# A change to a kernel

A Trainium2 kernel in Tile. Each change is traced through the code before it is run; then its result is given, and at the end why.

## The inputs

From the reference program:

~~~python
D_MODEL = 1024
BATCH = 1
SEQ = 256
DEPTH = 2
ATTN_WIDTH = D_MODEL // 2
ATTN_HEAD_DIM = 64
ATTN_HEADS = ATTN_WIDTH // ATTN_HEAD_DIM
MOBA_BLOCK = 256
MOBA_TOPK = 3
Q_CHUNK = 128
SSD_INNER = D_MODEL // 2
SSD_HEAD_DIM = 64
SSD_HEADS = SSD_INNER // SSD_HEAD_DIM
SSD_GROUPS = 2
SSD_STATE = 128
SSD_CONV = 4
SSD_CHUNK = 256
SSD_CONV_CH = SSD_INNER + 2 * SSD_GROUPS * SSD_STATE
IN_COLS = 3 * ATTN_WIDTH + SSD_INNER + SSD_CONV_CH + SSD_HEADS
MIX_WIDTH = ATTN_WIDTH + SSD_INNER
CONF_KERNEL = 31
FFN_HIDDEN = -(-8 * D_MODEL // (3 * 256)) * 256
N_EVEN = (DEPTH + 1) // 2
N_ODD = DEPTH // 2
DN_ALPHA = (2 * DEPTH) ** 0.25
DN_BETA = (8 * DEPTH) ** -0.25
LN_EPS = 1e-5
RMS_EPS = 1e-5
kernel_name = 'moba_mamba2_conformer_deepnorm_hybrid'
_first_inputs = setup_inputs
_narrow_inputs = setup_inputs
~~~

The reference program's inputs, by name, type and shape:

~~~text
x: float32 [1, 256, 1024]
mix_w_in: float32 [1, 1024, 3080]
ssd_conv_w: float32 [1, 4, 1024]
ssd_conv_b: float32 [1, 1024]
ssd_dt_bias: float32 [1, 8]
ssd_a_log: float32 [1, 8]
ssd_d: float32 [1, 8]
ssd_norm_w: float32 [1, 512]
mix_w_out: float32 [1, 1024, 1024]
conv_w_pw1: float32 [1, 1024, 2048]
conv_b_pw1: float32 [1, 2048]
conv_dw_w: float32 [1, 31, 1024]
conv_dw_b: float32 [1, 1024]
conv_ln_g: float32 [1, 1024]
conv_ln_b: float32 [1, 1024]
conv_w_pw2: float32 [1, 1024, 1024]
conv_b_pw2: float32 [1, 1024]
ffn_w_gate: float32 [2, 1024, 2816]
ffn_w_up: float32 [2, 1024, 2816]
ffn_w_down: float32 [2, 2816, 1024]
ln_mix_g: float32 [2, 1024]
ln_mix_b: float32 [2, 1024]
ln_ffn_g: float32 [2, 1024]
ln_ffn_b: float32 [2, 1024]
~~~

## The kernel

This version passes the check below. Parts that the changes do not touch are left out, as marked.

~~~python
from contextlib import ExitStack, contextmanager
import numpy as np
import concourse.bass as bass
import concourse.tile as tile
from concourse import mybir
from concourse.masks import make_identity
from concourse._compat import with_exitstack
F32 = mybir.dt.float32
F32R = mybir.dt.float32r
AF = mybir.ActivationFunctionType
ALU = mybir.AluOpType
AX = mybir.AxisListType
PSUM = bass.MemoryType.PSUM
P = 128
S = 256
D = 1024
KT = D // P
HID = 2816
NJ = HID // P
CONF = 31
PAD = CONF - 1
ALPHA = 4.0 ** 0.25
EPS = 1e-5
NEG = -1e30
C_CW, C_CB, C_DS, C_NW, C_BPW, C_DW, C_DB, C_LG, C_LB, C_DQ = (
    0, 32, 40, 44, 48, 64, 312, 320, 328, 336)
R_SSD, NSSD, R_LN, R_BP2 = 0, 16, 16, 16 + 8 * 1024
N_IN, N_OUT, N_FFN, N_PW1, N_PW2 = 12, 4, 33, 8, 4
NCHUNK = N_IN + N_OUT + 2 * N_FFN + N_PW1 + N_PW2
RING = 5
RAW = 3
NX = 3
FIRST = 2
WARM = 7
HALVES = [(0, 1024), (1024, 2048)]
START = [(0, 512), (512, 1024), (1024, 1536), (1536, 2048)]
QUADS = [5, 4, 4, 5, 4, 5, 5, 5]
POOL_T = [7, 7, 6, 7, 6, 3, 4, 3]
LAG = 4
HALVED = 1
HS_BUFS, HP_BUFS, AP_BUFS = 3, 7, 4
PATIENCE = dict(PE=0, ACT=200, DVE=150, GP=60, SP=200)
AHEAD = 400
NPRM = C_DQ + 4 * sum(QUADS)
class Pools:
    def __init__(self, tc):
        self.tc, self.ring, self.first, self.closed = tc, {}, {}, []
        self.live = {}
    @contextmanager
    def pool(self, name, bufs=1, **kw):
        with self.tc.tile_pool(name=name, bufs=bufs, **kw) as p:
            yield Pool(self, p, name, bufs)
        self.closed += self.live.pop(name, [])
class Pool:
    def __init__(self, rec, pool, name, bufs):
        self.rec, self.pool, self.name, self.bufs = rec, pool, name, bufs
        self.after = list(rec.closed)
    def tile(self, shape, dtype, name, tag=None, bufs=None):
        kw = {k: v for k, v in (("tag", tag), ("bufs", bufs)) if v is not None}
        t = self.pool.tile(shape, dtype, name=name, **kw)
        n = t.tensor.name
        self.rec.ring[n] = ((self.name, tag or n), bufs or self.bufs, self.after)
        self.rec.live.setdefault(self.name, []).append(n)
        return t
def issue_order(tc, nc, pools):
    PE, ACT, DVE, GP, SP = (getattr(mybir.EngineType, n)
                            for n in ("PE", "Activation", "DVE", "Pool", "SP"))
    trace = nc.cur_bb.bb.instructions
    fixed = ("TilePoolBoundary", "TileManualSchedule")
    ins = [i for i in trace if str(i.opcode) not in fixed]
    def aps(xs):
        out = []
        for a in xs:
            b = getattr(a, "bass_ap", None)
            if b is not None:
                out.append(b)
        return out
    def region(b):
# ... lines 79 to 83 left out
        for s, n in reversed(ap[1:]):
            m = 0
            if s == 0:
                continue
            for k in range(n):
                m |= mask << (k * s)
            mask = m
        return t.name, p0, p0 + ap[0][1], mask << f0
    def in_dram(b):
        return pools.ring.get(b.tensor.name, ((None, None),))[0][0] == "dram"
    def free(b):
        n = 1
        for s, c in list(b.ap)[1:]:
            n *= c
        return n
    def in_psum(b):
        return pools.ring.get(b.tensor.name, ((None, None),))[0][0] in ("pacc", "pgu", "pms")
    def cost(i):
        o, r = aps(i.outs), aps(i.ins)
        op = str(i.opcode)
        if "Register" in op:
            return 50
        n = max([free(b) for b in o] + [free(b) for b in r if i.engine in (DVE,)])
        if i.engine == PE:
            if o and o[0].ap[0][1] < P and region(o[0])[1] > 0:
# ... lines 109 to 117 left out
        if i.engine == DVE:
# ... lines 119 to 121 left out
            return n * 1.042 + 69 + 61 * ptr
        if i.engine == GP:
            if op != "TensorTensor":
                return 1.04 * n + 60 if op != "TensorScalarPtr" else 260 + 3.33 * n if n > 4 else 180
            return 2.1 * n + 149 + (370 if n < 8 else 0)
        return 600
    eng = [i.engine for i in ins]
    cst = [cost(i) for i in ins]
    N = len(ins)
    deps = [dict() for _ in range(N)]
    acc = {}
    users = {}
    rings = {}
    dma_n = [0] * N
    for k, i in enumerate(ins):
        w = aps(i.outs)
        r = aps(i.ins)
        for b, wr in [(b, False) for b in r] + [(b, True) for b in w]:
            nm = b.tensor.name
            if nm not in pools.ring:
                dma_n[k] = max(dma_n[k], free(b) * b.ap[0][1])
                continue
            if eng[k] == SP:
                dma_n[k] = max(dma_n[k], free(b) * b.ap[0][1])
            p0, p1, m = (0, 128, 1) if in_psum(b) or in_dram(b) else region(b)[1:]
            if nm not in acc:
                acc[nm] = []
                key, bufs, after = pools.ring[nm]
                rings.setdefault(key, []).append(nm)
                for a in after:
                    for u in users.get(a, ()):
                        deps[k][u] = 1
            elif users[nm][0] != k:
                deps[k].setdefault(users[nm][0], 0)
            keep = []
            for e in acc[nm]:
                j, ewr, q0, q1, em = e
                hit = j != k and p0 < q1 and q0 < p1 and (em & m)
                same = eng[j] == PE and eng[k] == PE and wr and ewr and j != k
                if (wr or ewr) and (hit or same):
                    deps[k][j] = 1
                if not (wr and hit and p0 <= q0 and q1 <= p1 and em & ~m == 0):
                    keep.append(e)
            keep.append((k, wr, p0, p1, m))
            acc[nm] = keep
            users.setdefault(nm, []).append(k)
    for e in (GP, DVE):
        mine, mv = [], None
        for k, i in enumerate(ins):
            if eng[k] != e:
                continue
            if "Register" in str(i.opcode):
                for j in mine:
                    deps[k][j] = 1
                mv = k
            elif mv is not None:
                deps[k][mv] = 1
            mine.append(k)
    before = []
    for k in range(N):
        if eng[k] == PE:
            before.append(k)
        elif eng[k] == SP and len(before) > AHEAD:
            deps[k].setdefault(before[-1 - AHEAD], 0)
    last, group, prev = None, [], []
    func = [None] * N
    NAME = {PE: "PE", ACT: "ACT", DVE: "DVE", GP: "GP", SP: "SP"}
    for k, i in enumerate(ins):
        if eng[k] != ACT:
            continue
        f = str(getattr(i, "func", "")).split(".")[-1]
        if f not in ("Silu", "Exp", "Sigmoid"):
            continue
        func[k] = f
        if f != last:
            prev, group, last = group, [], f
        for j in prev:
            deps[k][j] = 0
        group.append(k)
    users = {t: sorted(set(u)) for t, u in users.items()}
    LAT = {PE: 205, ACT: 140, DVE: 145, GP: 95, SP: 900}
    PAIR = {(PE, PE): 0, (PE, GP): 290, (ACT, PE): 160, (ACT, GP): 182, (DVE, DVE): 118,
            (DVE, GP): 173, (GP, GP): 130}
    def lat(j, k):
        return PAIR.get((eng[j], eng[k]), LAT[eng[j]])
    succ = [[] for _ in range(N)]
    for k in range(N):
        for j in deps[k]:
            succ[j].append(k)
    dur = [max(c, d * 4 / 360.0) if eng[k] == SP else c for k, (c, d) in enumerate(zip(cst, dma_n))]
    tail = [0.0] * N
    heirs = [[] for _ in range(N)]
    for ts in rings.values():
        for a, b in zip(ts, ts[pools.ring[ts[0]][1]:]):
            for k in users[a]:
                if k < users[b][0]:
                    heirs[k].append(users[b][0])
    nxt = None
    for k in reversed(range(N)):
# ... lines 221 to 223 left out
        for s in heirs[k]:
            t = max(t, tail[s] + LAT[eng[k]])
        if eng[k] == PE:
            if nxt is not None:
                t = max(t, tail[nxt])
# ... lines 229 to 231 left out
    ring_pos, ring_live = {}, {}
    tile_left = {t: len(u) for t, u in users.items()}
    tiles_of = [[] for _ in range(N)]
    for t, u in users.items():
# ... lines 236 to 262 left out
    def slot_time(k):
        t0 = 0.0
        for t in tiles_of[k]:
            if users[t][0] == k:
                key = pools.ring[t][0]
                if rings[key][ring_pos[key]] != t or not frees[key]:
                    return None
                t0 = max(t0, min(frees[key]))
        return t0
    done = 0
    while done < N:
# ... lines 274 to 304 left out
        else:
# ... lines 306 to 312 left out
            elif e == GP:
                ov = max(0.0, min(st + d, dve[1]) - max(st, dve[0]))
                if ov > 0:
                    clock[DVE] += 0.5 * ov if d > 600 else 0
                    d = max(d + 0.1 * ov, dve[1] + 100 - st if d < 600 else 0)
                gp_from = st
            end = clock[e] = st + d
        order[e].append(k)
        done += 1
        for t in tiles_of[k]:
            key = pools.ring[t][0]
            if users[t][0] == k:
                frees[key].remove(min(frees[key]))
# ... lines 326 to 329 left out
        for s in succ[k]:
            left[s] -= 1
            avail[s] = max(avail[s], end + lat(k, s) if deps[s][k] else st)
            if left[s] == 0:
                ready[eng[s]].append(s)
    where = {}
    for k in sorted(range(N), key=lambda k: (start[k], k)):
        where[k] = len(where)
    seq = sorted(range(N), key=lambda k: where[k])
    pool_of = {}
    for t in users:
        pool_of.setdefault(pools.ring[t][0][0], []).append(min(where[k] for k in users[t]))
    marks = []
    later = [i for i in trace if str(i.opcode) in fixed]
    at = N
    for i in reversed(later):
        if str(i.opcode) == "TilePoolBoundary" and "op=alloc" in str(i):
            name = str(i).split("pool=")[1].split()[0]
            at = min([at] + pool_of.get(name, []))
        if "Begin" in str(i):
# ... lines 350 to 352 left out
    new, m = [], 0
    for n, k in enumerate(seq):
        while m < len(marks) and marks[m][0] <= n:
            new.append(marks[m][1])
            m += 1
        new.append(ins[k])
    new += [x[1] for x in marks[m:]]
    assert len(new) == len(trace)
    trace[:] = new
    return {ins[k].name: (start[k], dur[k]) for k in range(N)}
class Flow:
    def __init__(self, nc, pool, w):
        self.nc, self.pool, self.w = nc, pool, w
        self.raw, self.parts = [], []
        self.steps = 0
        self.todo = [(i, c) for i in range(NCHUNK) for c in (START if i == 0 else HALVES)]
        self.pos = 0
        self.done = 0
        self.tasks = []
        self.ready = set()
    def load(self, c=(0, 2048)):
        if c[0] == 0:
            i = len(self.raw)
            self.raw.append(self.pool.tile([P, 2048], F32, name=f"wr{i}", tag="wr", bufs=RAW))
        self.nc.sync.dma_start(self.raw[-1][:, slice(*c)], self.w[len(self.raw) - 1][:, slice(*c)])
    def split(self):
        nc = self.nc
        i, c = self.todo[self.steps]
        self.steps += 1
        if c[0] == 0:
            while len(self.raw) < min(i + RAW, NCHUNK):
                self.load()
            self.parts.append(
                (self.pool.tile([P, 2048], F32R, name=f"wh{i}", tag="wh", bufs=RING),
                 self.pool.tile([P, 2048], F32R, name=f"wl{i}", tag="wl", bufs=RING)))
        sl = slice(*c)
        hi, lo = self.parts[i]
        nc.scalar.activation(hi[:, sl], self.raw[i][:, sl], AF.Copy)
        nc.vector.tensor_sub(lo[:, sl], self.raw[i][:, sl], hi[:, sl])
    def may_split(self):
        return self.steps < len(self.todo) and self.todo[self.steps][0] < self.done + RING
    def next(self):
        i = self.pos
        self.pos += 1
        while self.steps < len(self.todo) and self.todo[self.steps][0] <= i:
            self.split()
        return self.parts[i]
    def free(self, n=1):
        self.done += n
    def add(self, gen, delay=0):
        self.tasks.append([gen, delay])
    def step(self):
        for t in list(self.tasks):
            if t[1] > 0:
                t[1] -= 1
                continue
            try:
                next(t[0])
            except StopIteration:
                self.tasks.remove(t)
    def tick(self):
        if self.may_split():
            self.split()
        self.step()
    def drain(self):
        while self.tasks:
            self.step()
    def until(self, *names):
        while not set(names) <= self.ready:
            self.step()
@with_exitstack
def trunk(ctx: ExitStack, tc: tile.TileContext, pools, w, prm, rows, x, xt, out):
    nc = tc.nc
    act, vec, pe, pool = nc.scalar, nc.vector, nc.tensor, nc.gpsimd
    cp = ctx.enter_context(pools.pool(name="cp", bufs=1))
    wp = ctx.enter_context(pools.pool(name="wp", bufs=1))
    pacc = ctx.enter_context(pools.pool(name="pacc", bufs=4, space=PSUM))
    pgu = ctx.enter_context(pools.pool(name="pgu", bufs=2, space=PSUM))
    pms = ctx.enter_context(pools.pool(name="pms", bufs=2, space=PSUM))
    dram = ctx.enter_context(pools.pool(name="dram", bufs=3, space=bass.MemoryType.DRAM))
    flow = Flow(nc, wp, w)
    tick = flow.tick
    def acc_bank(name):
        return pacc.tile([P, 512], F32, name=name, tag="acc")
    def acc4(n):
        return [[acc_bank(f"{n}{t}{f}") for f in range(2)] for t in range(2)]
    def misc(name):
        return pms.tile([P, 512], F32, name=name, tag="misc")
    def gu(name):
        return pgu.tile([P, 512], F32, name=name, tag="gu")
    def mm3(o, lh, ll, rh, rl, start, stop):
        pe.matmul(o, lh, rh, start=start, stop=False)
        pe.matmul(o, lh, rl, start=False, stop=False)
        pe.matmul(o, ll, rh, start=False, stop=stop)
    def half(t):
        return slice(t * P, (t + 1) * P)
    def cols(f):
        return slice(f * 512, (f + 1) * 512)
    xh = cp.tile([P, KT, S], F32R, name="xh")
    xl = cp.tile([P, KT, S], F32R, name="xl")
    xtok = cp.tile([P, 2, D], F32, name="xtok")
    prmt = cp.tile([P, C_DQ], F32, name="prmt")
    ident = cp.tile([P, P], F32, name="ident")
    make_identity(nc, ident)
    id4 = cp.tile([P, 32], F32, name="id4")
# ... lines 458 to 461 left out
    mhalf = cp.tile([P, 4], F32, name="mhalf")
    pool.memset(mhalf, -0.5)
    def rsqrt(dst, src, scale, n):
        t = cp.tile([P, n], F32, name="rs", tag=f"rs{n}", bufs=4)
        if scale == 1.0:
            pool.tensor_scalar(t, src, EPS, None, op0=ALU.add)
        else:
            pool.tensor_scalar(t, src, scale, EPS, op0=ALU.mult, op1=ALU.add)
        pool.tensor_tensor(dst, t, mhalf[:, :n], ALU.pow)
    spare = cp.tile([P, 1], F32, name="spare")
    def table(func):
        act.activation(spare, mhalf[:, :1], func)
    def ln_rows(i):
        t = cp.tile([P, 2, D], F32, name=f"gb{i}", tag="lngb")
        nc.sync.dma_start(t, rows[R_LN + i * 2 * D:R_LN + (i + 1) * 2 * D]
                          .rearrange("(a d) -> a d", a=2).partition_broadcast(P))
        return t
    class Norm:
        def __init__(self, n, acc, gb):
            self.n, self.acc, self.gb = n, acc, gb
            self.st = [cp.tile([P, 2, 6], F32, name=f"st{n}{t}", tag=f"st{t}") for t in range(2)]
            self.mv = [cp.tile([P, 2], F32, name=f"mv{n}{t}", tag=f"mv{t}") for t in range(2)]
            self.rstd = [cp.tile([P, 1], F32, name=f"rd{n}{t}", tag=f"rd{t}") for t in range(2)]
        def sum(self, t, f):
            r = xtok[:, t, cols(f)]
            vec.scalar_tensor_tensor(r, r, ALPHA, self.acc[t][f], op0=ALU.mult, op1=ALU.add)
            vec.bn_stats(self.st[t][:, f, :], r)
        def stat(self, t):
            vec.bn_aggr(self.mv[t], self.st[t])
            rsqrt(self.rstd[t], self.mv[t][:, 1:2], 1.0, 1)
            for f in range(2):
                r = xtok[:, t, cols(f)]
                vec.scalar_tensor_tensor(r, r, self.mv[t][:, 0:1], self.gb[:, 0, cols(f)],
                                         op0=ALU.subtract, op1=ALU.mult)
        def fin(self, t, f, aside=False):
            r, b = xtok[:, t, cols(f)], self.gb[:, 1, cols(f)]
            if aside:
                act.activation(r, r, AF.Copy, scale=self.rstd[t])
                pool.tensor_add(r, r, b)
            else:
                vec.scalar_tensor_tensor(r, r, self.rstd[t], b, op0=ALU.mult, op1=ALU.add)
        def flip(self, t, f):
            ps = misc(f"lt{self.n}{t}{f}")
            for i in range(4):
                pe.transpose(ps[:, half(i)], xtok[:, t, half(4 * f + i)], ident)
            src = ps.rearrange("p (i t) -> p i t", i=4)
            hi, lo = [v[:, 4 * f:4 * f + 4, half(t)] for v in (xh, xl)]
            act.activation(hi, src, AF.Copy)
            return lambda: vec.tensor_sub(lo, src, hi)
# ... lines 511 to 544 left out
        def middle():
            l0 = nm.flip(1, 0)
            l1 = nm.flip(1, 1)
            l0()
            l1()
        head(middle)
    def wstat(name, bank=gu):
        hi, lo = flow.next()
        o = bank(name).rearrange("p (c t) -> p c t", c=2)
        for c in range(2):
            for k in range(KT):
                sl = slice(k * 256 + c * P, k * 256 + (c + 1) * P)
                mm3(o[:, c, :], hi[:, sl], lo[:, sl], xh[:, k, :], xl[:, k, :],
                    k == 0, k == KT - 1)
                if k % 4 == 3:
                    if c == 1 and k == KT - 1:
                        flow.free()
                    tick()
        return o
# ... lines 564 to 583 left out
    def tail_of(acc, ch, ops):
        def tail(t, f, parts=None):
            for n in range(len(ch)) if parts is None else parts:
                hi, lo = ch[n]
                for j, (lh, ll) in enumerate(ops[n]):
                    sl = slice(j * 1024 + f * 512, j * 1024 + f * 512 + 512)
                    mm3(acc[t][f], lh[:, half(t)], ll[:, half(t)], hi[:, sl], lo[:, sl],
                        False, n == len(ch) - 1 and j == 1)
                if t == 1 and f == 1:
                    flow.free()
                tick()
        tail.n = len(ch)
        return tail
    def xstat_out(acc, ops, start):
        hi, lo = flow.next()
        for j, (lh, ll) in enumerate(ops):
            for t in range(2):
                for f in range(2):
                    sl = slice(j * 1024 + f * 512, j * 1024 + f * 512 + 512)
                    mm3(acc[t][f], lh[:, half(t)], ll[:, half(t)], hi[:, sl], lo[:, sl],
                        start and j == 0, False)
                if j == 1 and t == 1:
                    flow.free()
                tick()
    class Ffn:
        def __init__(self, n):
            self.n, self.h = n, {}
        def head(self, scope, middle):
            self.st, self.fp = scope
            by_halves(f"fh{self.n}", self.evac)(middle)
        def tiles(self, j):
            self.h[j] = tuple(self.fp.tile([P, S], F32R, name=f"{a}{self.n}_{j}", tag=a, bufs=7)
                              for a in ("hh", "hl"))
            return self.h[j]
        def evac(self, i, t, o):
            if t == 0:
                self.tiles(i)
            hh, hl = self.h[i]
            sg = self.fp.tile([P, P], F32, name="sgt", tag="sgt", bufs=3)
            act.activation(sg, o[:, :P], AF.Silu)
            vec.tensor_mul(sg, sg, o[:, P:])
            yield
            ps = misc(f"ht{i}{t}")
            pe.transpose(ps[:, :P], sg, ident)
            act.activation(hh[:, half(t)], ps[:, :P], AF.Copy)
            vec.tensor_sub(hl[:, half(t)], ps[:, :P], hh[:, half(t)])
        def side(self, j, o):
            hh, hl = self.tiles(j)
            sg = self.fp.tile([P, S], F32, name="sg", tag="sg", bufs=3)
            h = self.fp.tile([P, S], F32, name="h", tag="h", bufs=3)
            act.activation(sg, o[:, 0, :], AF.Silu)
            yield
            vec.tensor_mul(h, sg, o[:, 1, :])
            act.activation(hh, h, AF.Copy)
            vec.tensor_sub(hl, h, hh)
        def run(self):
            nd = NJ // 2
            acc = None
            for j in range(NX, NJ):
                o = wstat(f"f{self.n}_{j}")
                flow.add(self.side(j, o))
                if j % 2 == 1 and j < NJ - 1:
                    d = (j - 3) // 2
                    if acc is None:
                        acc = acc4(f"fa{self.n}")
                    xstat_out(acc, [self.h[2 * d + i] for i in range(2)], d == 0)
            flow.drain()
            ch = [flow.next() for _ in range(2)]
            tail = tail_of(acc, ch, [[self.h[2 * d + i] for i in range(2)]
                                     for d in (nd - 2, nd - 1)])
            return acc, tail
    l0 = ExitStack()
    lp = l0.enter_context(pools.pool(name="l0", bufs=1))
    def tk(name, dt=F32):
        return lp.tile([P, S], dt, name=name, tag="tk", bufs=20)
    xtr = xtok.rearrange("p t (k s) -> p (t k) s", s=S)
    wdt = lp.tile([P, 64], F32, name="wdt")
    rowt = lp.tile([P, NSSD], F32, name="rowt")
    xt3 = xt.rearrange("(k p) t -> p k t", p=P)
    for a, b in START:
        ks = slice(a // 256, b // 256)
        nc.sync.dma_start(xtr[:, ks, :], xt3[:, ks, :])
        flow.load((a, b))
    nc.sync.dma_start(prmt[:, :C_BPW], prm[:, :C_BPW])
    for c in HALVES:
        flow.load(c)
    nc.sync.dma_start(wdt, prm[:, NPRM:NPRM + 64])
    nc.sync.dma_start(prmt[:, C_BPW:], prm[:, C_BPW:C_DQ])
    wdp = lp.tile([P, KT, 32], F32, name="wdp")
    pool.memset(wdp, 0.0)
    pool.tensor_copy(wdp[:, :, :8], wdt.rearrange("p (k h) -> p k h", k=KT))
    warm = lp.tile([P, P], F32, name="warm")
    vec.memset(warm, 1.0)
    pw = misc("warm")
    for n in range(WARM):
        pe.matmul(pw[:, :P], warm, warm, start=True, stop=True)
    def first(name):
        o = [acc_bank(f"{name}{c}")[:, :S] for c in range(2)]
        for k in range(KT):
            for a, b in START if flow.pos == 0 else HALVES:
                if a != 256 * k:
                    continue
                if flow.pos == 0:
                    ks = slice(k, b // 256)
                    act.activation(xh[:, ks, :], xtr[:, ks, :], AF.Copy)
                    vec.tensor_sub(xl[:, ks, :], xtr[:, ks, :], xh[:, ks, :])
                flow.split()
            hi, lo = flow.parts[flow.pos]
            for c in range(2):
                sl = slice(k * 256 + c * P, k * 256 + (c + 1) * P)
                mm3(o[c], hi[:, sl], lo[:, sl], xh[:, k, :], xl[:, k, :], k == 0, k == KT - 1)
        flow.pos += 1
        flow.free()
        return o
    nc.sync.dma_start(rowt, rows[R_SSD:R_SSD + NSSD].partition_broadcast(P))
    dtb, alog = rowt[:, 0:8], rowt[:, 8:16]
    tri = lp.tile([P, 384], F32, name="tri")
    pool.memset(tri, 1.0)
    for c in (0, 256):
        pool.affine_select(tri[:, c:c + P], tri[:, c:c + P], pattern=[[1, P]],
                           compare_op=ALU.is_ge, fill=0.0, base=0, channel_multiplier=-1)
    dist = lp.tile([P, 384], F32, name="dist")
    for c, b in ((0, 0), (128, -128), (256, 0)):
        pool.iota(dist[:, c:c + P], pattern=[[1, P]], base=b, channel_multiplier=-1,
                  allow_small_or_imprecise_dtypes=True)
        if c != 128:
            pool.affine_select(dist[:, c:c + P], dist[:, c:c + P], pattern=[[-1, P]],
                               compare_op=ALU.is_ge, fill=NEG, base=0, channel_multiplier=1)
    sel = lp.tile([P, 8], F32R, name="sel")
    pool.tensor_copy(sel, id4[:, :8])
    qs = lp.tile([P, 8], F32, name="qs")
    pool.memset(qs, 0.0)
    for h in range(8):
        pool.memset(qs[(h % 2) * 64:(h % 2) * 64 + 64, h:h + 1], 0.125 * 2.0 ** (h + 1))
    xbc, ready = {}, flow.ready
    def conv4(o, tiles):
        a = [lp.tile([P, S], F32, name=f"ca{c}", tag="ca", bufs=4) for c in tiles]
        cw = [prmt[:, C_CW + 4 * c:C_CW + 4 * c + 4] for c in tiles]
        for i, c in enumerate(tiles):
            act.activation(a[i], o[i], AF.Identity, scale=cw[i][:, 3:4],
                           bias=prmt[:, C_CB + c:C_CB + c + 1])
# ... lines 725 to 731 left out
        yield
        for i, c in enumerate(tiles):
            xbc[c] = tk(f"xbc{c}")
            act.activation(xbc[c], a[i], AF.Silu)
            ready.add(c)
    u, dt, e, rr, r2, ser = [lp.tile([P, 2, 8], F32, name=n) for n in
                             ("u", "dt", "e", "rr", "r2", "ser")]
    nadt = lp.tile([P, 2, 4, 32], F32, name="nadt")
    pool.memset(nadt, 0.0)
    aexp = lp.tile([P, 8], F32, name="aexp")
    acs = lp.tile([P, 16], F32, name="acs")
    pd = lp.tile([P, S], F32, name="pd")
    ct = lp.tile([P, S], F32R, name="ct")
    cbm = lp.tile([P, 2, 384], F32, name="cbm")
    xdt = lp.tile([P, 2, 8, 64], F32, name="xdt")
    ys = [lp.tile([P, S], F32, name=f"y{c}") for c in range(4)]
    tri0, ones = tri[:, 0:P], tri[:, P:2 * P]
    def ssd():
        ps = misc("pd")
        for r in range(2):
            for j in range(4):
                pe.matmul(ps[32 * j:32 * j + 32, :S], wdp[:, 4 * r + j, :], xtr[:, 4 * r + j, :],
                          start=r == 0, stop=r == 1, tile_position=(0, 32 * j))
        act.activation(pd, ps[:, :S], AF.Copy)
        yield
        pdt = misc("pdt")
        for t in range(2):
            pe.matmul(pdt[:, t * 8:t * 8 + 8], pd[:, half(t)], id4[:, :8], start=True, stop=True)
        vec.tensor_add(u, pdt[:, :16].rearrange("p (t h) -> p t h", t=2),
                       dtb[:, None, :].to_broadcast([P, 2, 8]))
        vec.tensor_scalar(e, u, -1.0, None, op0=ALU.mult)
        vec.tensor_tensor(e, e, u, ALU.min)
        while not {4, 5, 6, 7} <= ready:
            yield
        for g in range(2):
            pcb = misc(f"pcb{g}")
            pe.matmul(pcb[:, 0:256], xbc[4 + g][:, 0:P], xbc[6 + g], start=True, stop=True)
            pe.matmul(pcb[:, 256:384], xbc[4 + g][:, P:], xbc[6 + g][:, P:], start=True, stop=True)
            vec.tensor_mul(cbm[:, g, :], pcb[:, :384], tri)
            yield
# ... lines 772 to 776 left out
        vec.tensor_scalar(rr, e, 2.0, None, op0=ALU.add)
# ... lines 778 to 787 left out
        vec.scalar_tensor_tensor(ser, ser, 2.0, rr, op0=ALU.add, op1=ALU.mult)
        vec.scalar_tensor_tensor(dt, u, 0.0, ser, op0=ALU.max, op1=ALU.add)
# ... lines 790 to 793 left out
        nt = [nadt[:, t, 0, :8] for t in range(2)]
        pe.matmul(pcs[:, 0:8], tri0, nt[0], start=True, stop=True)
        pe.matmul(pcs[:, 8:16], ones, nt[0], start=True, stop=False)
        pe.matmul(pcs[:, 8:16], tri0, nt[1], start=False, stop=True)
        vec.tensor_scalar(acs, pcs[:, :16], -1.0, None, op0=ALU.mult)
        pct = misc("pct")[:, :S]
        nt = [nadt[:, t].rearrange("p a h -> p (a h)") for t in range(2)]
        pe.matmul(pct[:, 0:P], nt[0], tri0, start=True, stop=True)
        pe.matmul(pct[:, P:S], nt[0], ones, start=True, stop=False)
        pe.matmul(pct[:, P:S], nt[1], tri0, start=False, stop=True)
        act.activation(ct, pct, AF.Copy)
        vec.tensor_sub(ct[32:64, :], pct[32:64, :], ct[32:64, :])
        yield
        for t in range(2):
            px = misc(f"px{t}")
            for c in range(4):
                pe.transpose(px[:, half(c)], xbc[c][:, half(t)], ident)
            px3 = px.rearrange("p (h d) -> p h d", h=8)
            vec.tensor_mul(xdt[:, t], px3, dt[:, t, :][:, :, None].to_broadcast([P, 8, 64]))
            yield
        ems = {}
        def decay(h):
            pb = misc(f"pb{h}")
            pe.matmul(pb[:, :S], sel[:, h:h + 1].to_broadcast([P, P]), ct, start=True, stop=True)
            em = lp.tile([P, 384], F32, name=f"em{h}", tag="em", bufs=4)
            act.activation(em[:, 0:256], pb[:, 0:256], AF.Relu, bias=acs[:, h:h + 1])
            act.activation(em[:, 256:384], pb[:, P:256], AF.Relu, bias=acs[:, 8 + h:9 + h])
            act.activation(em, em, AF.Exp, scale=-1.0)
            vec.tensor_mul(em, em, cbm[:, h // 4, :])
            ems[h] = em
        def apply(c):
            py = acc_bank(f"py{c}")
            side2(py, lambda s, h: xdt[:, s, h, :], ems, c)
            vec.scalar_tensor_tensor(ys[c], xbc[c], prmt[:, C_DS + c:C_DS + c + 1], py[:, :S],
                                     op0=ALU.mult, op1=ALU.add)
# ... lines 829 to 837 left out
    def qk_evac(o, n, query):
        for c in range(2):
            if query:
                for h in (2 * (n + c), 2 * (n + c) + 1):
                    qh[h] = tk(f"qh{h}")
                    act.activation(qh[h], o[:, c, :], AF.Copy, scale=qs[:, h:h + 1])
            else:
                kk[n + c - 4] = tk(f"kk{n + c - 4}")
                act.activation(kk[n + c - 4], o[:, c, :], AF.Copy)
        ready.add(f"qk{n}")
        yield
# ... lines 849 to 863 left out
    v = lp.tile([P, 2, 512], F32, name="v")
    sm = lp.tile([P, 8, 2], F32, name="sm")
    mx = lp.tile([P, 8, 2], F32, name="mx")
    mh, ml = {}, {}
    pts = {}
    def softmax(hs):
        scs = {}
        def scores(h):
# ... lines 872 to 874 left out
            sc = lp.tile([P, 384], F32, name=f"sc{h}", tag="sc", bufs=3)
# ... lines 876 to 884 left out
        def flip(h):
            pt = misc(f"pt{h}")
            for i in range(3):
                pe.transpose(pt[:, half(i)], scs[h][:, half(i)], ident)
            pts[h] = lp.tile([P, 384], F32, name=f"pts{h}", tag="pts", bufs=4)
            act.activation(pts[h], pt[:, :384], AF.Copy)
        for h in hs:
            scores(h)
# ... lines 893 to 899 left out
    def attend(hs):
        for c in range(hs[0] // 2, hs[-1] // 2 + 1):
            po = misc(f"po{c}")
            side2(po, lambda s, h: v[:, s, h * 64:h * 64 + 64], pts, c)
            parts(c, po)
            yield
    def side2(o, lhs, rhs, c):
        for l, blk, s in ((0, 0, 0), (1, 1, 0), (1, 2, 1)):
            for b in range(2):
                pe.matmul(o[b * 64:b * 64 + 64, half(l)], lhs(s, 2 * c + b),
                          rhs[2 * c + b][:, half(blk)], start=s == 0, stop=s == l)
    def parts(k, p):
        mh[k], ml[k] = tk(f"mh{k}", F32R), tk(f"ml{k}", F32R)
        act.activation(mh[k], p[:, :S], AF.Copy)
        vec.tensor_sub(ml[k], p[:, :S], mh[k])
    def gated(n, o):
        sq = [lp.tile([P, S], F32, name=f"sq{n}{i}", tag="ca", bufs=4) for i in range(2)]
        for i in range(2):
            y, zs = ys[2 * n + i], lp.tile([P, S], F32, name=f"zs{n}{i}", tag="zs", bufs=2)
# ... lines 919 to 922 left out
        yield
        ps = misc(f"ms{n}")
        for t in range(2):
            pe.matmul(ps[:, t:t + 1], sq[0][:, half(t)], ones[:, :1], start=True, stop=True)
        ms, rs = [lp.tile([P, 2], F32, name=f"{a}{n}", tag=a, bufs=2) for a in ("ms", "rs")]
        act.activation(ms, ps[:, :2], AF.Copy)
        rsqrt(rs, ms, 1.0 / 256, 2)
        yield
        rg = misc(f"rg{n}")[:, :S]
        for t in range(2):
            pe.matmul(rg[:, half(t)], rs[:, t:t + 1].to_broadcast([P, P]), ident,
                      start=True, stop=True)
        yield
        for i in range(2):
            y, k = ys[2 * n + i], 4 + 2 * n + i
            vec.scalar_tensor_tensor(y, y, prmt[:, C_NW + k - 4:C_NW + k - 3], rg,
                                     op0=ALU.mult, op1=ALU.mult)
            parts(k, y)
        ready.add(f"z{n}")
    for n, tiles in enumerate(((4, 5), (6, 7), (0, 1), (2, 3))):
        if n < FIRST:
            o = first(f"xbc{tiles[0]}")
        else:
            o = wstat(f"xbc{tiles[0]}")
            o = [o[:, 0, :], o[:, 1, :]]
        flow.add(conv4(o, tiles))
        if n == 0:
            flow.add(ssd(), 5)
    for t, o in enumerate(xstat_in("v", acc_bank)):
        act.activation(v[:, t, :], o, AF.Copy)
    def qk_pair(c):
        for name, n in (("q", c), ("k", 4 + c)):
            flow.add(qk_evac(wstat(f"{name}{n}"), n, name == "q"))
    qk_pair(0)
    flow.add(softmax(range(0, 4)), 1)
    z = [wstat(f"z{n}", acc_bank) for n in range(2)]
    nc.sync.dma_start(xtok, x[0].rearrange("(t p) d -> p t d", p=P))
    gb = ln_rows(0)
    flow.until("p3", "y")
# ... lines 962 to 977 left out
    def to_ffn0():
        l0.close()
        dgp = ctx.enter_context(pools.pool(name="dg", bufs=1))
        dg["q"] = dgp.tile([P, 4 * sum(QUADS), 32], F32, name="dq")
        dg["p"] = dgp.tile([P, 4 * sum(QUADS)], F32, name="dp")
        return scope("f0")
    def scope(name):
        st = ExitStack()
        return st, st.enter_context(pools.pool(name=name, bufs=1))
    dw = prmt[:, C_DW:C_DW + 8 * CONF].rearrange("p (c k) -> p c k", c=8)
    def diagonals():
        n = 0
        nc.sync.dma_start(dg["p"], prm[:, C_DQ:NPRM])
        for c in range(8):
            m = 4 * QUADS[c]
            if m:
                sl = slice(n, n + m)
                pool.tensor_tensor(dg["q"][:, sl, :], id4[:, None, :].to_broadcast([P, m, 32]),
                                   dg["p"][:, sl, None].to_broadcast([P, m, 32]), ALU.mult)
                n += m
                yield
# ... lines 999 to 1004 left out
    def to_conv():
        f0.st.close()
        co.append(ctx.enter_context(pools.pool(name="co", bufs=1)))
        return scope("ci")
    class Conv:
        def head(self, middle):
            self.st, self.p = to_conv()
            self.zt = co[0].tile([P, 2, D], F32, name="zt")
            self.st8 = co[0].tile([P, 2, 8, 6], F32, name="st8")
            self.mv = co[0].tile([P, 2, 2], F32, name="cmv")
            self.rstd = co[0].tile([P, 2], F32, name="crs")
            self.bp2 = co[0].tile([P, D], F32R, name="bp2")
            self.ones = co[0].tile([P, P], F32R, name="ones")
            table(AF.Sigmoid)
            self.pt, self.open = {}, {}
            by_halves("pwh", self.evac)(middle)
        def evac(self, c, t, o):
            xc = self.p.tile([P, 256], F32, name=f"xc{c}{t}", tag="xc", bufs=3)
            act.activation(xc, o, AF.Copy)
            yield
            if t == 0:
                self.pt[c] = acc_bank(f"pt{c}").rearrange("p (c t) -> p c t", c=2)
            for i in range(2):
                pe.transpose(self.pt[c][:, i, half(t)], xc[:, half(i)], ident)
            if t == 1:
                self.glu(c, self.pt.pop(c))
        def glu(self, c, o):
            sg = self.p.tile([P, S], F32, name=f"sg{c}", tag="sg", bufs=2)
            act.activation(sg, o[:, 1, :], AF.Sigmoid, bias=prmt[:, C_BPW + 8 + c:C_BPW + 9 + c])
            hp = self.p.tile([P, PAD + S], F32, name=f"hp{c}", tag="hp", bufs=HP_BUFS)
            vec.memset(hp[:, :PAD], 0.0)
            vec.scalar_tensor_tensor(hp[:, PAD:], o[:, 0, :], prmt[:, C_BPW + c:C_BPW + c + 1], sg,
                                     op0=ALU.add, op1=ALU.mult)
            self.spread(c, hp)
        def spread(self, c, hp):
            nq, n0 = QUADS[c], CONF - POOL_T[c]
            hs = None
            if nq:
                wd = S + 4 * nq - 4
                hd = dram.tile([P, wd + 3], F32, name=f"hd{c}", tag="hd")
                nc.sync.dma_start(hd, hp[:, :wd + 3])
                if c == 7:
                    hs = cp.tile([P, 2, D], F32, name="hs7", tag="lngb")
                    hs = hs.rearrange("p a d -> p (a d)")[:, :4 * wd]
                    hs = hs.rearrange("p (i t) -> p i t", i=4)
                else:
                    hs = self.p.tile([P, 4, wd], F32, name=f"hs{c}", tag="hs", bufs=HS_BUFS)
# ... lines 1052 to 1054 left out
            ap = self.p.tile([P, S], F32, name=f"ap{c}", tag="ap", bufs=AP_BUFS)
            act.activation(ap, hp[:, n0:n0 + S], AF.Identity, scale=dw[:, c, n0:n0 + 1],
                           bias=prmt[:, C_DB + c:C_DB + c + 1])
            for k in range(n0 + 1, CONF):
                pr = self.p.tile([P, S], F32, name=f"pr{c}{k}", tag="pr", bufs=4)
# ... lines 1060 to 1065 left out
        def taps(self, c, t=None):
# ... lines 1067 to 1075 left out
            a = self.p.tile([P, S], F32, name=f"hc{c}", tag="hc", bufs=2)
# ... lines 1077 to 1084 left out
        def norm(self, t):
            vec.bn_aggr(self.mv[:, t, :], self.st8[:, t])
            rsqrt(self.rstd[:, t:t + 1], self.mv[:, t, 1:2], 1.0, 1)
            for f in range(2):
                z = self.zt[:, t, cols(f)]
                vec.tensor_scalar(z, z, self.mv[:, t, 0:1], self.rstd[:, t:t + 1],
                                  op0=ALU.subtract, op1=ALU.mult)
        def swish(self, t):
# ... lines 1093 to 1095 left out
            for f in range(2):
# ... lines 1097 to 1100 left out
                for i in range(4):
                    c = 4 * f + i
                    hi, lo = xh[:, c, half(t)], xl[:, c, half(t)]
                    sw = co[0].tile([P, P], F32, name=f"sw{c}{t}", tag="sw", bufs=2)
# ... lines 1105 to 1109 left out
        def bias(self):
            raw = self.zt[:, 0, :]
            vec.tensor_scalar(self.ones, ident, 0.0, 1.0, op0=ALU.mult, op1=ALU.add)
            pool.memset(raw, 0.0)
            for r in (0, 32):
                nc.sync.dma_start(raw[r:r + 1, :], rows[R_BP2:R_BP2 + D].partition_broadcast(1))
            act.activation(self.bp2, raw, AF.Copy)
            vec.tensor_sub(self.bp2[32:33, :], raw[32:33, :], self.bp2[32:33, :])
# ... lines 1118 to 1146 left out
    def to_ffn1():
        cv.st.close()
        return scope("f1")
# ... lines 1150 to 1154 left out
    f1.st.close()
def _chunks(i):
    w_in, w_out = i['mix_w_in'][0], i['mix_w_out'][0]
    def ws(*blocks):
        c = np.concatenate([b.reshape(KT, P, 1, P) for b in blocks], axis=2)
        return c.transpose(1, 0, 2, 3).reshape(P, 2048)
    def cols(m, c):
        return m[:, c * P:(c + 1) * P]
    def rows2(m, c):
        return m[c * 256:(c + 1) * 256].reshape(2, P, D).transpose(1, 0, 2).reshape(P, 2048)
    def half(m, c):
        return m[c * 512:(c + 1) * 512].reshape(4, P, 512).transpose(1, 0, 2).reshape(P, 2048)
    out = []
    out += [ws(cols(w_in, c), cols(w_in, c + 1)) for c in (20, 22, 16, 18)]
    out += [half(w_in[:, 1024:1536], h) for h in range(2)]
    out += [ws(cols(w_in, c), cols(w_in, c + 1)) for c in (0, 4, 12, 14, 2, 6)]
    out += [rows2(w_out, c) for c in (2, 3, 0, 1)]
    def ffn(n):
        g, u, d = i['ffn_w_gate'][n], i['ffn_w_up'][n], i['ffn_w_down'][n]
        for j in range(NJ):
            out.append(ws(cols(g, j), cols(u, j)))
            if j % 2 == 1 and j >= 3:
                out.append(rows2(d, (j - 3) // 2))
        out.append(rows2(d, NJ // 2 - 1))
    ffn(0)
    for c in range(8):
        out.append(ws(cols(i['conv_w_pw1'][0], c), cols(i['conv_w_pw1'][0], 8 + c)))
    out += [rows2(i['conv_w_pw2'][0], c) for c in range(4)]
    ffn(1)
    return np.stack(out)
def _params(i):
    def tiles(a, n):
        return a.reshape(n, P, -1).transpose(1, 0, 2).reshape(P, -1)
    def quads(c):
        q = QUADS[c]
        a = i['conv_dw_w'][0][:4 * q, c * P:(c + 1) * P].reshape(q, 4, 4, 32)
        return a.transpose(1, 3, 0, 2).reshape(P, 4 * q)
    prm = np.concatenate([
        tiles(i['ssd_conv_w'][0].T, 8), tiles(i['ssd_conv_b'][0], 8),
        tiles(np.repeat(i['ssd_d'][0], 64), 4), tiles(i['ssd_norm_w'][0], 4),
        tiles(i['conv_b_pw1'][0], 16),
        tiles(i['conv_dw_w'][0].T, 8), tiles(i['conv_dw_b'][0], 8),
        tiles(i['conv_ln_g'][0], 8), tiles(i['conv_ln_b'][0], 8)]
        + [quads(c) for c in range(8) if QUADS[c]]
        + [tiles(i['mix_w_in'][0][:, 3072:3080], 8)], axis=1)
    rows = np.concatenate(
        [i['ssd_dt_bias'][0], i['ssd_a_log'][0]]
        + [i[n][l] for l in range(2) for n in
           ('ln_mix_g', 'ln_mix_b', 'ln_ffn_g', 'ln_ffn_b')]
        + [i['conv_b_pw2'][0]])
    return prm, rows
def kernel(**inputs):
    import concourse.bacc as _bacc
    import concourse.tile as _tile
    from concourse.bass_utils import run_bass_kernel_spmd as _run
    i = {k: np.asarray(v) for k, v in inputs.items()}
    prm, rows = _params(i)
    host = {'in_w_dram': _chunks(i), 'in_prm_dram': prm, 'in_rows_dram': rows,
            'in_x_dram': i['x'], 'in_xt_dram': i['x'][0].T}
    nc = _bacc.Bacc("TRN2", target_bir_lowering=False, num_devices=1)
    arrays, args = {}, []
    for name, a in host.items():
        a = np.ascontiguousarray(a)
        arrays[name] = a
        args.append(nc.dram_tensor(name, a.shape, mybir.dt.from_np(a.dtype),
                                   kind="ExternalInput").ap())
    args.append(nc.dram_tensor("out_0_dram", (1, S, D), F32, kind="ExternalOutput").ap())
    with _tile.TileContext(nc) as tc:
        pools = Pools(tc)
        with tc.manual_schedule():
            trunk(tc, pools, *args)
        issue_order(tc, nc, pools)
    r = _run(nc, [arrays], core_ids=[0])
    return r.results[0]["out_0_dram"]
~~~

## The check

Each version is built for the chip and then run in the instruction-level simulator with its race detector on. The run must end, and the outputs must be finite and agree with the reference within bounds. A version can fail by a data race, a semaphore race, a deadlock, NaN or inf, wrong values, a read of memory that it has not written, or a refusal by the build. The simulator fills memory that was never written with NaN and refuses most reads of bytes that still belong to an earlier tile. Tile gives a tile its slot at its first write; tiles of one tag take their slots in the order in which the code first writes them, while other ready work may be reordered; a deadlock over slots is found when the kernel is built.

## Change 1, to the kernel above

~~~diff
--- before.py
+++ after.py
@@ -30,10 +30,10 @@
 RING = 5
 RAW = 3
 NX = 3
-FIRST = 2
-WARM = 7
+WARM = 9
 HALVES = [(0, 1024), (1024, 2048)]
-START = [(0, 512), (512, 1024), (1024, 1536), (1536, 2048)]
+START = [(0, 0, 256), (0, 256, 512), (1, 0, 512), (0, 512, 1024), (1, 512, 1024),
+         (0, 1024, 1536), (1, 1024, 1536), (0, 1536, 2048), (1, 1536, 2048)]
 QUADS = [5, 4, 4, 5, 4, 5, 5, 5]
 POOL_T = [7, 7, 6, 7, 6, 3, 4, 3]
 LAG = 4
@@ -46,6 +46,7 @@
     def __init__(self, tc):
         self.tc, self.ring, self.first, self.closed = tc, {}, {}, []
         self.live = {}
+        self.keep = set()
     @contextmanager
     def pool(self, name, bufs=1, **kw):
         with self.tc.tile_pool(name=name, bufs=bufs, **kw) as p:
@@ -177,6 +178,15 @@
             elif mv is not None:
                 deps[k][mv] = 1
             mine.append(k)
+    last_of = {}
+    for k, i in enumerate(ins):
+        if i.name in pools.keep:
+            if eng[k] in last_of:
+                deps[k].setdefault(last_of[eng[k]], 0)
+            last_of[eng[k]] = k
+    for k in range(N):
+        if eng[k] == SP and k > last_of[SP]:
+            deps[k].setdefault(last_of[SP], 0)
     before = []
     for k in range(N):
         if eng[k] == PE:
@@ -363,9 +373,9 @@
 class Flow:
     def __init__(self, nc, pool, w):
         self.nc, self.pool, self.w = nc, pool, w
-        self.raw, self.parts = [], []
+        self.raw, self.parts = [None], []
         self.steps = 0
-        self.todo = [(i, c) for i in range(NCHUNK) for c in (START if i == 0 else HALVES)]
+        self.todo = [(i, c) for i in range(2, NCHUNK) for c in HALVES]
         self.pos = 0
         self.done = 0
         self.tasks = []
@@ -374,21 +384,24 @@
         if c[0] == 0:
             i = len(self.raw)
             self.raw.append(self.pool.tile([P, 2048], F32, name=f"wr{i}", tag="wr", bufs=RAW))
-        self.nc.sync.dma_start(self.raw[-1][:, slice(*c)], self.w[len(self.raw) - 1][:, slice(*c)])
+        self.nc.sync.dma_start(self.raw[-1][:, slice(*c)], self.w[len(self.raw) - 2][:, slice(*c)])
     def split(self):
-        nc = self.nc
         i, c = self.todo[self.steps]
         self.steps += 1
         if c[0] == 0:
             while len(self.raw) < min(i + RAW, NCHUNK):
                 self.load()
-            self.parts.append(
-                (self.pool.tile([P, 2048], F32R, name=f"wh{i}", tag="wh", bufs=RING),
-                 self.pool.tile([P, 2048], F32R, name=f"wl{i}", tag="wl", bufs=RING)))
-        sl = slice(*c)
-        hi, lo = self.parts[i]
-        nc.scalar.activation(hi[:, sl], self.raw[i][:, sl], AF.Copy)
-        nc.vector.tensor_sub(lo[:, sl], self.raw[i][:, sl], hi[:, sl])
+            self.place()
+        self.cut(i, c, self.raw[i][:, slice(*c)])
+    def place(self):
+        i = len(self.parts)
+        self.parts.append(
+            (self.pool.tile([P, 2048], F32R, name=f"wh{i}", tag="wh", bufs=RING),
+             self.pool.tile([P, 2048], F32R, name=f"wl{i}", tag="wl", bufs=RING)))
+    def cut(self, i, c, src):
+        hi, lo = [v[:, slice(*c)] for v in self.parts[i]]
+        self.nc.scalar.activation(hi, src, AF.Copy)
+        self.nc.vector.tensor_sub(lo, src, hi)
     def may_split(self):
         return self.steps < len(self.todo) and self.todo[self.steps][0] < self.done + RING
     def next(self):
@@ -421,7 +434,7 @@
         while not set(names) <= self.ready:
             self.step()
 @with_exitstack
-def trunk(ctx: ExitStack, tc: tile.TileContext, pools, w, prm, rows, x, xt, out):
+def trunk(ctx: ExitStack, tc: tile.TileContext, pools, w, prm, rows, x, xw, out):
     nc = tc.nc
     act, vec, pe, pool = nc.scalar, nc.vector, nc.tensor, nc.gpsimd
     cp = ctx.enter_context(pools.pool(name="cp", bufs=1))
@@ -656,17 +669,23 @@
     lp = l0.enter_context(pools.pool(name="l0", bufs=1))
     def tk(name, dt=F32):
         return lp.tile([P, S], dt, name=name, tag="tk", bufs=20)
-    xtr = xtok.rearrange("p t (k s) -> p (t k) s", s=S)
+    xwt = [xtok, cp.tile([P, 2, D], F32, name="xw1", tag="lngb")]
+    def piece(a, b):
+        o = 2 * a % 2048
+        return xwt[a // 1024].rearrange("p t d -> p (t d)")[:, o:o + 2 * (b - a)]
+    def xtr(k):
+        for n, a, b in START:
+            if n == 0 and a <= 256 * k < b:
+                return piece(a, b)[:, 256 * k - a:256 * k - a + 256]
     wdt = lp.tile([P, 64], F32, name="wdt")
     rowt = lp.tile([P, NSSD], F32, name="rowt")
-    xt3 = xt.rearrange("(k p) t -> p k t", p=P)
-    for a, b in START:
-        ks = slice(a // 256, b // 256)
-        nc.sync.dma_start(xtr[:, ks, :], xt3[:, ks, :])
-        flow.load((a, b))
+    start_at = len(nc.cur_bb.bb.instructions)
+    for n, a, b in START:
+        if n == 0:
+            nc.sync.dma_start(piece(a, b), xw[:, 2 * a:2 * b])
+        else:
+            flow.load((a, b))
     nc.sync.dma_start(prmt[:, :C_BPW], prm[:, :C_BPW])
-    for c in HALVES:
-        flow.load(c)
     nc.sync.dma_start(wdt, prm[:, NPRM:NPRM + 64])
     nc.sync.dma_start(prmt[:, C_BPW:], prm[:, C_BPW:C_DQ])
     wdp = lp.tile([P, KT, 32], F32, name="wdp")
@@ -677,24 +696,32 @@
     pw = misc("warm")
     for n in range(WARM):
         pe.matmul(pw[:, :P], warm, warm, start=True, stop=True)
-    def first(name):
-        o = [acc_bank(f"{name}{c}")[:, :S] for c in range(2)]
-        for k in range(KT):
-            for a, b in START if flow.pos == 0 else HALVES:
-                if a != 256 * k:
-                    continue
-                if flow.pos == 0:
-                    ks = slice(k, b // 256)
-                    act.activation(xh[:, ks, :], xtr[:, ks, :], AF.Copy)
-                    vec.tensor_sub(xl[:, ks, :], xtr[:, ks, :], xh[:, ks, :])
-                flow.split()
-            hi, lo = flow.parts[flow.pos]
-            for c in range(2):
-                sl = slice(k * 256 + c * P, k * 256 + (c + 1) * P)
-                mm3(o[c], hi[:, sl], lo[:, sl], xh[:, k, :], xl[:, k, :], k == 0, k == KT - 1)
-        flow.pos += 1
-        flow.free()
+    def first():
+        o = [[acc_bank(f"first{n}{c}")[:, :S] for c in range(2)] for n in range(2)]
+        for n in range(2):
+            flow.place()
+        for n, a, b in START:
+            if n == 0:
+                xs, ks = piece(a, b)[:, :b - a], slice(a // 256, b // 256)
+                xs = xs.rearrange("p (k s) -> p k s", s=S)
+                act.activation(xh[:, ks, :], xs, AF.Copy)
+                vec.tensor_sub(xl[:, ks, :], xs, xh[:, ks, :])
+                flow.cut(0, (a, b), piece(a, b)[:, b - a:])
+            for k in range(a // 256, b // 256):
+                if n == 1 and k % 2 == 0:
+                    c = k * 256, k * 256 + 512
+                    flow.cut(1, c, flow.raw[1][:, slice(*c)])
+                hi, lo = flow.parts[n]
+                for c in range(2):
+                    sl = slice(k * 256 + c * P, k * 256 + (c + 1) * P)
+                    mm3(o[n][c], hi[:, sl], lo[:, sl], xh[:, k, :], xl[:, k, :],
+                        k == 0, k == KT - 1)
+        flow.pos = 2
+        flow.free(2)
         return o
+    ahead = first()
+    pools.keep.update(i.name for i in nc.cur_bb.bb.instructions[start_at:]
+                      if i.engine != mybir.EngineType.Pool)
     nc.sync.dma_start(rowt, rows[R_SSD:R_SSD + NSSD].partition_broadcast(P))
     dtb, alog = rowt[:, 0:8], rowt[:, 8:16]
     tri = lp.tile([P, 384], F32, name="tri")
@@ -750,7 +777,7 @@
         ps = misc("pd")
         for r in range(2):
             for j in range(4):
-                pe.matmul(ps[32 * j:32 * j + 32, :S], wdp[:, 4 * r + j, :], xtr[:, 4 * r + j, :],
+                pe.matmul(ps[32 * j:32 * j + 32, :S], wdp[:, 4 * r + j, :], xtr(4 * r + j),
                           start=r == 0, stop=r == 1, tile_position=(0, 32 * j))
         act.activation(pd, ps[:, :S], AF.Copy)
         yield
@@ -940,8 +967,8 @@
             parts(k, y)
         ready.add(f"z{n}")
     for n, tiles in enumerate(((4, 5), (6, 7), (0, 1), (2, 3))):
-        if n < FIRST:
-            o = first(f"xbc{tiles[0]}")
+        if n < 2:
+            o = ahead[n]
         else:
             o = wstat(f"xbc{tiles[0]}")
             o = [o[:, 0, :], o[:, 1, :]]
@@ -1209,8 +1236,11 @@
     from concourse.bass_utils import run_bass_kernel_spmd as _run
     i = {k: np.asarray(v) for k, v in inputs.items()}
     prm, rows = _params(i)
-    host = {'in_w_dram': _chunks(i), 'in_prm_dram': prm, 'in_rows_dram': rows,
-            'in_x_dram': i['x'], 'in_xt_dram': i['x'][0].T}
+    chunks = _chunks(i)
+    xt = i['x'][0].T.reshape(KT, P, S).transpose(1, 0, 2).reshape(P, KT * S)
+    xw = np.concatenate([m[:, a:b] for n, a, b in START if n == 0 for m in (xt, chunks[0])], axis=1)
+    host = {'in_w_dram': chunks[1:], 'in_prm_dram': prm, 'in_rows_dram': rows,
+            'in_x_dram': i['x'], 'in_xw_dram': xw}
     nc = _bacc.Bacc("TRN2", target_bir_lowering=False, num_devices=1)
     arrays, args = {}, []
     for name, a in host.items():
~~~

### Trace

**Step 1. Hunks in order.**
- `FIRST` goes, `WARM` becomes 9, and `START` becomes nine triples (chunk, a, b).
- `Pools.keep` is a new set. `issue_order` chains kept instructions per engine and puts later SP DMAs after the last kept one.
- `Flow`: `raw` starts as `[None]`, `todo` starts at chunk 2, and `load` indexes `w[len(self.raw) - 2]`. `split` is cut into `place` and `cut`. Tags are wr, wh and wl.
- `trunk` takes `xw`. `xw1` is a new cp tile on tag `lngb`. `piece` and `xtr(k)` are new.
- `first()` now runs chunks 0 and 1 together, over four acc banks.
- `ssd` reads `xtr(4 * r + j)`. The xbc loop takes `ahead[n]`.
- Host: `in_w_dram` is `chunks[1:]`, and `in_xw_dram` interleaves x and chunk 0.

**Step 2. Does the host layout match `piece`?**
`xt` becomes [128, 2048] with column k*256+s. The pieces for n == 0 are (0,256), (256,512), (512,1024), (1024,1536), (1536,2048). Each contributes b-a columns of x and then b-a of weights, so a piece starts at column 2a, and the DMA source `xw[:, 2 * a:2 * b]` covers exactly it.

In SBUF, `o = 2 * a % 2048`. The first piece is `xtok` 0..512, the second 512..1024, the third 1024..2048. For a = 1024 the tile is `xwt[1]` at 0..1024, and for a = 1536 at 1024..2048. No piece overlaps another, and none crosses a tile end. Both tiles are 2*1024 F32 wide.

`xtr(5)`: 1280 lies in (1024,1536), so the slice is 256..512 of that piece, which is x block 5. `xtr(0)` gives 0..256 and `xtr(7)` gives 256..512 of the last piece. Every k has one owner.

**Step 3. Are raw, weight and part indices shifted consistently?**
First `flow.load((0, 512))`: i = 1, tile `wr1`, raw length 2, source `w[0]` = chunks[1]. The other three n = 1 pieces have a nonzero start and reuse `raw[-1]`, so chunk 1 is fully loaded.

First later split: `todo[0]` is (2, (0,1024)). The loop `while len(self.raw) < min(i + RAW, NCHUNK)` runs to 5 and loads wr2, wr3, wr4 from w[1], w[2], w[3], which are chunks 2, 3, 4. `place` uses `len(self.parts)` = 2, equal to i, and `cut` reads `raw[2]`.

Middle: chunk 40 gets `raw[40]` from w[39], chunks[40]. Last: length 94 reads w[92], the final row of the 93. `next` begins at `flow.pos = 2` and returns `parts[2]`.

**Step 4. Can wr or wh slots lock?**
wr has three slots: wr1, wr2, wr3. wr4 needs the readers of wr1 to finish. Those are the `flow.cut(1, ...)` calls in `first`, traced before any split, and they wait only on work traced earlier. wh and wl have five slots. `flow.free(2)` gives done = 2, so `may_split` stops below 7. wh5 reuses wh0, whose last matmuls are already traced. No cycle appears.

**Step 5. `first()` by hand.**
Trip (0,0,256): xs is 256 wide, reshaped to one k; xh[:,0:1] and xl are written; `cut(0, (0,256), piece[:, 256:])` writes wh0 0..256; k = 0 matmuls read columns 0..256. Trip (0,256,512) does k = 1.

Trip (1,0,512): at k = 0, `cut(1, (0,512), ...)` fills both k blocks, and k = 1 needs no cut. xh blocks 0 and 1 exist. Trip (0,512,1024) does k = 2, 3, and (1,512,1024) follows. Last trip (1,1536,2048): cut at k = 6, and stop at k = 7. Every matmul reads parts already written in the trace. The loop's reuse of `c` as tuple and then integer is harmless, since `cut` precedes the inner loop.

Shapes and dtypes: ACT writes F32R from F32 in SBUF, and DVE subtracts with both inputs starting at partition 0. The two SBUF inputs share a quadrant, so the Vector hang condition is absent.

**Step 6. Do the interleaved accumulation groups damage each other?**
Four groups are open at once. The PSUM page of the Trainium skill says a starting matmul clears written-bits over its whole 2 KiB bank, on the quadrants written. Each `acc_bank` is [P, 512] F32, a full bank, and pacc has bufs=4, so each group owns its bank. Only k == 0 of a group starts it. No clearing crosses groups.

Next demand on `acc`: `xstat_in("v", acc_bank)` needs two banks. Two `wstat` calls, using gu, come first and tick four times each, so both `conv4` tasks have made their traced reads of `o[i]`. Part of `conv4` is left out, but its printed accesses come before its first yield. First-write order is first00, first01, first10, first11.

**Step 7. Is `xw1` overwritten while still needed?**
`lngb` in cp has one slot, next taken by `gb = ln_rows(0)`. Readers of `xw1` are the copies, subtractions and cuts in `first` and the r = 1 matmuls of `ssd`. `ssd` is added with delay 5: five ticks count down and the sixth runs its first section, within the second `wstat`'s ticks. `ln_rows(0)` is traced after v, qk_pair and z. So the new tile's write follows every reader in trace order, and release orders it. The same count covers `nc.sync.dma_start(xtok, x[0]...)`. Both tiles are 8 KiB per partition, so the slot does not grow.

**Step 8. Does the `keep` chain form a cycle or fail?**
Names come from `start_at` to the end of `first`, without Pool. Each added edge goes from an earlier trace index to a later one on the same engine, with value 0, a start order. All other edges also point backwards in trace, so no cycle exists among them. `last_of[SP]` is set: nine piece DMAs and three parameter DMAs are kept. The later SP edge uses `k > last_of[SP]`, again backwards.

Could a kept PE chain starve a slot? PE runs 9 warm matmuls into one misc bank, then 96 into the four acc banks. No kept instruction needs a slot released by an unkept, later one. `AHEAD` = 400 is not reached by 105 matmuls. Slot simulation lines are partly left out; nothing printed makes them stall.

**Step 9. Remaining names.**
`FIRST`, `xt3` and the old `xtr[...]` have no printed use left; `START` is always unpacked as triples. Argument order w, prm, rows, x, xw, out matches `trunk`. The `wdp` pool copy still reads `wdt` after its DMA, by tracked dependence.

**Step 10. Weighing.**
No fault was found. The riskiest new access is the `ssd` read of `xw1` in the shared `lngb` slot, closed by `flow.add(ssd(), 5)` running before `gb = ln_rows(0)`. The remaining doubt lies in the left-out scheduler lines. The forecast is that the version passes.

Verdict before the run: it passes the check (chance of passing: 88 in 100).

### Result

The version passed the check.

## Why change 1 passed

A near version read memory that it had not written, or went out of bounds:

~~~text
RuntimeError: Attempt to read data for sbuf tensor xh_74 (id: 6) accessed memory that's uninitialized
~~~

From that version to this one:

~~~diff
--- before.py
+++ after.py
@@ -33,6 +33,6 @@
 WARM = 9
 HALVES = [(0, 1024), (1024, 2048)]
-START = [(0, 0, 256), (0, 256, 512), (1, 0, 1024), (0, 512, 1024), (0, 1024, 1536),
-         (1, 1024, 2048), (0, 1536, 2048)]
+START = [(0, 0, 256), (0, 256, 512), (1, 0, 512), (0, 512, 1024), (1, 512, 1024),
+         (0, 1024, 1536), (1, 1024, 1536), (0, 1536, 2048), (1, 1536, 2048)]
 QUADS = [5, 4, 4, 5, 4, 5, 5, 5]
 POOL_T = [7, 7, 6, 7, 6, 3, 4, 3]
~~~

The place most easily broken is the order of `START`. `first()` walks it in trace order. An n = 0 entry writes its `xh` and `xl` blocks, and every entry, n = 1 included, issues matmuls that read `xh[:, k, :]` for its own k. A chunk 1 entry is sound only if earlier n = 0 entries cover all its k. The code's loop sets this rule: a read traced before its write is ordered before it.

The passing list keeps it. `(1, 0, 512)` reads blocks 0 and 1 after two x pieces. `(0, 512, 1024)` precedes `(1, 512, 1024)`, `(0, 1024, 1536)` precedes `(1, 1024, 1536)`, and `(0, 1536, 2048)` precedes `(1, 1536, 2048)`.

The near version placed `(1, 0, 1024)` before `(0, 512, 1024)`, so the k = 2 and k = 3 matmuls read `xh` blocks not yet written. The message names `xh_74` as uninitialized; it names no instruction, so the k = 2 matmul is the likely reader. `(1, 1024, 2048)` before `(0, 1536, 2048)` would have repeated the fault at k = 6 and 7, which that run did not reach. Only `START` differs between the two versions.

The trace in hindsight. Step 5 decided it: it ran `first()` entry by entry, noted at (1,0,512) that "xh blocks 0 and 1 exist", and put (0,512,1024) before (1,512,1024). That is the order the near version broke. Step 10 named the `ssd` read of `xw1` as riskiest instead; its count holds, with the sixth of eight ticks starting `ssd`. Recounted: 9 + 96 = 105 matmuls and 12 kept SP DMAs. Steps 6 and 8 touched left-out lines of `conv4` and the scheduler and said so, and step 6 also leaned on the left-out `xstat_in` for its two banks. The pass settles those doubts for the simulator, not for the chip.

To carry over. When a list such as `START` sets both load and compute order and two weight chunks share the x blocks, check for each second-chunk entry that earlier entries have written every x block it reads.
